# A change to a kernel

A Trainium2 kernel in raw Bass. Each change is traced through the code before it is run; then its result is given, and at the end why.

## The inputs

From the reference program:

~~~python
D_MODEL = 1024
BATCH = 1
SEQ = 512
DEPTH = 1
DEC_BATCH = 8
DEC_SEQ = 16
PAST_LEN = 512
CHUNK = 64
N_MEM = 256
EPS = 1e-6
GDN_HEADS = 4
GDN_DK = 128
GDN_DV = 128
GDN_CONV = 4
GDN_QK = GDN_HEADS * GDN_DK
GDN_V = GDN_HEADS * GDN_DV
GDN_CONV_DIM = 2 * GDN_QK + GDN_V
SC_DIM = 256
SC_GROUPS = 4
SC_CONV = 3
SB_HEADS = 4
SB_DH = 64
SB_W = SB_HEADS * SB_DH
SB_BLOCK = 128
D_MIX = GDN_V + SC_DIM + SB_W
IN_SIZES = (GDN_QK, GDN_QK, GDN_V, GDN_V, GDN_HEADS, GDN_HEADS,
            SC_DIM, SC_DIM, SC_DIM, SB_W, SB_W, SB_W)
D_IN = 2 * GDN_QK + 2 * GDN_V + 2 * GDN_HEADS + 3 * SC_DIM + 3 * SB_W
MEM_HEADS = 4
MEM_DH = 128
MEM_W = MEM_HEADS * MEM_DH
D_FF = 2816
FFN_CONV = 3
kernel_name = "hybrid_streaming_encoder_step"
F32 = jnp.float32
~~~

The reference program's inputs, by name, type and shape:

~~~text
x_prompt: float32 [1, 512, 1024]
x_sample: float32 [8, 16, 1024]
mem_prompt: float32 [1, 256, 1024]
state_gdn: float32 [1, 8, 4, 128, 128]
cache_gdn_conv: float32 [1, 8, 3, 1536]
cache_sc_conv: float32 [1, 8, 2, 256]
cache_sb_k: float32 [1, 8, 512, 4, 64]
cache_sb_v: float32 [1, 8, 512, 4, 64]
cache_mem_k: float32 [1, 8, 256, 4, 128]
cache_mem_v: float32 [1, 8, 256, 4, 128]
cache_ffn_conv: float32 [1, 8, 2, 2816]
norm_mix_g: float32 [1, 1024]
w_in: float32 [1, 1024, 3592]
gdn_conv_w: float32 [1, 4, 1536]
gdn_A_log: float32 [1, 4]
gdn_dt_bias: float32 [1, 4]
gdn_norm_g: float32 [1, 128]
sc_conv_w: float32 [1, 3, 256]
sc_norm_g: float32 [1, 256]
sb_norm_g: float32 [1, 256]
w_mix_out: float32 [1, 1024, 1024]
norm_mem_g: float32 [1, 1024]
mem_in_norm_g: float32 [1, 1024]
w_mq: float32 [1, 1024, 512]
w_mk: float32 [1, 1024, 512]
w_mv: float32 [1, 1024, 512]
mq_norm_g: float32 [1, 128]
mk_norm_g: float32 [1, 128]
w_mo: float32 [1, 512, 1024]
norm_ffn_g: float32 [1, 1024]
w_gate: float32 [1, 1024, 2816]
w_up: float32 [1, 1024, 2816]
ffn_conv_w: float32 [1, 3, 2816]
w_down: float32 [1, 2816, 1024]
~~~

## The kernel

This version passes the check below. Parts that the changes do not touch are left out, as marked.

~~~python
# ... lines 1 to 6 stand in the diff
ACT = mybir.ActivationFunctionType
AX = mybir.AxisListType
P = 128
D_MODEL, SEQ, DEC_BATCH, DEC_SEQ, PAST_LEN = 1024, 512, 8, 16, 512
KD = D_MODEL // P
TOK = SEQ + DEC_BATCH * DEC_SEQ
PT = SEQ // P
NT = TOK // P
HALF = TOK // 2
N_MEM, EPS = 256, 1e-6
HEADS, DK = 4, 128
GDN_DIM = 3 * HEADS * DK
SC_DIM, SB_W, SB_DH = 256, 256, 64
D_IN = 3592
D_FF = 2816
FT = D_FF // P
GAB = 2048
# ... lines 24 to 29 stand in the diff
BLOCK = 64
LM_RING = 10
X_PARTS = 4
SAMPLE_LEVELS = 4
LANE_SIZES = (("w8", 64), ("cacheT", 288), ("cacheS", 32), ("gmk", 128), ("gcw", 48), ("scw", 6), ("gout", 8), ("gmq", 1),
              ("dtb", 4), ("alog", 4))
# ... lines 36 to 41 left out
EARLY = 1152
# ... lines 43 to 48 left out
CQ = R3 + 16 * TOK * 4
KT = CQ + 2 * TOK * 4
YB = KT + 2 * TOK * 4
TILE = 2048
# ... lines 53 to 55 left out
def hybrid_step(nc, A, O):
    ctx = ExitStack()
    with ctx:
        at_r5 = [R5]
        def at(name, shape, offset, dt=F32):
            return nc.alloc_sbuf_tensor_at(name, shape, dt, offset=offset)
        def keep(name, shape, dt=F32):
            n = 4
            for s in shape[1:]:
                n *= s
            t = at(name, shape, at_r5[0], dt)
            at_r5[0] += (n + 31) // 32 * 32
            return t
        def sem(name):
            return ctx.enter_context(nc.semaphore(name))
        def spread(ap, axis, shape):
            return ap.unsqueeze(axis).to_broadcast(shape)
# ... lines 73 to 76 left out
        scr = [at(f"scr{n}", [P, HEADS, P], R0 + 2048 * n) for n in range(10)]
# ... lines 78 to 98 left out
        mkraw = [at(f"mkraw{n}", [P, 2, 512], R1 + 12288 + 4096 * n if n < 7 else EARLY) for n in range(DEC_BATCH)]
        kmT = [at(f"kmT{n}", [P, HEADS, N_MEM], EARLY + 4096 * n if n < 3 else R5 + 3328 + 4096 * (n - 3) if n < 5
# ... lines 101 to 103 left out
        smp_vn, smp_o = [at(f"smp{n}", [P, HEADS, P], R1 + TILE * (4 + n)) for n in range(2)]
        rsrc = [[at(f"rsrc{n}{m}", [P, HEADS, P], CQ + TILE * (2 * n + m)) for m in range(2)] for n in range(2)]
        sqG = [at(f"sqG{n}", [P, TOK], CQ + TOK * 4 * n) for n in range(2)]
# ... lines 107 to 114 stand in the diff
        wraw = [at(f"wraw{n}", [P, BLK], R2 + BLK * 4 * n) for n in range(3)]
        wlo = [at(f"wlo{n}", [P, BLK], R2 + BLK * 4 * n, F32R) for n in range(3)]
        whi_gate = at("whi_gate", [P, BLK], EARLY + 4096, F32R)
        whi = [at(f"whi{n}", [P, BLK], R2 + BLK * 4 * (3 + n), F32R) for n in range(2)]
        qkvz = at("qkvz", [P, 16, TOK], R3)
# ... lines 120 to 157 left out
        ident = keep("ident", [P, P])
        ones = keep("ones", [P, P])
# ... lines 160 to 167 left out
        own8 = keep("own8", [P, DEC_BATCH])
# ... lines 169 to 171 left out
        epsc = keep("epsc", [P, 1])
        nA = keep("nA", [P, HEADS])
# ... lines 174 to 178 left out
        gmk, gcw, scw = lane("gmk", DK), lane("gcw", 12, 4), lane("scw", 2, 3)
        gout, gmq, dtb, alog = lane("gout", 8), lane("gmq", 1), lane("dtb", HEADS), lane("alog", HEADS)
        stat = keep("stat", [P, 3, 40])
        gains = keep("gains", [P, 2, KD])
        mstat = keep("mstat", [P, 4, NT, HEADS])
        gba = keep("gba", [P, NT, 8])
# ... lines 185 to 191 stand in the diff
        etotS = keep("etotS", [P, HEADS, DEC_BATCH])
        cst = keep("cst", [P, 12, 27])
        scst = keep("scst", [P, 2, 18])
# ... lines 195 to 199 left out
        bank = [ctx.enter_context(nc.psum_tensor(f"bank{b}", [P, 512], F32)) for b in range(8)]
        bank_full = [sem(f"bank_full{b}") for b in range(8)]
        bank_free = [sem(f"bank_free{b}") for b in range(8)]
        w_loaded = [sem(f"w_loaded{n}") for n in range(3)]
# ... lines 204 to 211 stand in the diff
            "max_ready", "prob_ready", *[f"mc_loaded{n}" for n in range(DEC_BATCH)],
            *[f"mv_loaded{n}" for n in range(DEC_BATCH)], "om_hi", "qz_ready", "ffn_conv", "ffn_silu", "ahi_ready",
            "alo_ready", "out_sb", "out_mk", "out_mv", "out_rows", "out_frows", "out_pstate", "out_sstate",
            "out_y", "dve_chain", "act_chain", "pool_chain")}
        def flat(t):
            return t[:, :, :].rearrange("p a b -> p (a b)")
# ... lines 218 to 232 left out
        def tri(i):
            return uptri if i < PT else up16
# ... lines 235 to 239 left out
        use = {}
# ... lines 241 to 245 left out
        def filled(eng, key):
            b, n = use[key]
            eng.wait_ge(bank_full[b], n)
            return b
        def evacuated(eng, key):
            b, n = use[key]
            eng.wait_ge(bank_free[b], n)
# ... lines 253 to 258 left out
        def lo_cut(eng, i):
            mine = sum(on_dve(j) == on_dve(i) for j in range(i + 1))
            eng.wait_ge(s["w_lo_dve" if on_dve(i) else "w_lo_ready"], mine)
        def passed(eng, key):
            kind, what = ends[key]
            if kind == "bank":
                filled(eng, what)
            else:
                eng.wait_ge(s["kstep"], what)
# ... lines 268 to 276 left out
        B_SC, B_SX = [cols(A["w_in"], SCOL + SC_DIM * n) for n in (1, 2)]
        B_QKV = [cols(A["w_in"], 256 * n) for n in range(6)]
        B_Z = [cols(A["w_in"], 256 * n) for n in (6, 7)]
        B_SB = cols(A["w_in"], SCOL)
# ... lines 281 to 293 left out
        NI = 20
        SB_ITEMS = [("p", h, i) for h in (0, 1) for i in range(PT)] + [("s", p, None) for p in range(4)] \
            + [("p", h, i) for h in (2, 3) for i in range(PT)]
        N_S = 2 * PT
        TILES_AT = [list(range(NT)) if l < SAMPLE_LEVELS else list(range(PT)) for l in range(LEVELS)]
        GN = (4, 5, 6, 7, 0, 1, 2, 3)
        UNITS = [(name, i, c, h) for name, i in [("sC", B_SC), ("sx", B_SX)] + [(("qkv", n), b) for n, b in enumerate(B_QKV)]
                 for c in range(2) for h in range(2)]
        EVENTS = NI + DEEP
# ... lines 303 to 308 stand in the diff
        block = ctx.enter_context(nc.Block())
        @block.tensor
        def _(pe):
            T = nc.tensor
            def take(key, long=False, at=None):
                at = "long" if long else at or ring[0]
                b = rings[at][ring_at[at] % len(rings[at])]
                ring_at[at] += 1
                turns[b] += 1
                use[key] = (b, turns[b])
                if turns[b] > 1:
                    pe.wait_ge(bank_free[b], turns[b] - 1)
                return b
            def done(ins, key):
                ins.then_inc(bank_full[use[key][0]], 1)
            def step(ins, key):
                ins.then_inc(s["kstep"], 1)
# ... lines 326 to 344 left out
            def across_half(name, i, h):
# ... lines 346 to 348 left out
                for c in range(2):
                    b = take((name, c, h))
                    for k in range(KD):
                        cs = slice(c * P, (c + 1) * P)
# ... lines 353 to 359 left out
            def unit(name, i, c, h, at="bulk"):
# ... lines 361 to 363 left out
                hs, cs = slice(h * HALF, (h + 1) * HALF), slice(c * P, (c + 1) * P)
# ... lines 365 to 373 left out
            def fill():
                unit(*next(fills), at="few")
# ... lines 376 to 401 left out
            def rows_tiles(name, half, blks, left, ts):
# ... lines 403 to 405 left out
                for i in blks:
# ... lines 407 to 409 left out
                    for b, t in zip(bs, ts):
                        tt = slice(t * P, (t + 1) * P)
# ... lines 412 to 530 left out
            pe.wait_ge(s["w8_ready"], 2)
# ... lines 532 to 539 left out
            def turn_gates():
# ... lines 541 to 543 left out
                for t in range(NT):
                    ins = T.transpose(bank[b][:, 8 * t:8 * t + 8], gT[0:8, t * P:(t + 1) * P], ident[0:8, 0:8])
                done(ins, ("gates", 2))
            def turn_keys():
                for t in range(NT):
                    evacuated(pe, ("ck", 0, t))
                for hp in range(2):
                    for g, ts in enumerate(((0, 1, 2, 3), (4,))):
                        b = take(("kT", hp, g))
# ... lines 553 to 558 stand in the diff
                unit(name, i, c, h)
# ... lines 560 to 565 stand in the diff
                    for hp in range(2):
                        for g in range(2):
# ... lines 568 to 572 left out
                    turn_values(back)
                if valued is not None:
# ... lines 575 to 622 stand in the diff
                        ins = T.matmul(packed(b)[half64(g), h, :], left[half64(g), h, :], right[half64(g), h, :],
                                       start=True, stop=True)
                return ins
            def turn_vk(i):
                tt = slice(i * P, (i + 1) * P)
                for name, f0 in (("Vt", 8), ("Kt", 4)):
                    b = take((name, i))
                    for h in range(HEADS):
                        ins = T.transpose(bank[b][:, h * P:(h + 1) * P], qkvz[:, f0 + h, tt], ident[:, :])
# ... lines 632 to 722 left out
            for i in range(PT):
                tt = slice(i * P, (i + 1) * P)
# ... lines 725 to 781 left out
            def memory_rows(name, blks, part, bs, behind=lambda kk: None):
                lo_cut(pe, blks[part])
                wh, wl = wv(whi, blks[part]), wv(wlo, blks[part])
                for kk in range(4):
                    k = 4 * part + kk
                    for t in range(2):
                        o, tt = bank[bs[t]][:, :], slice(t * P, (t + 1) * P)
# ... lines 789 to 1068 left out
        def _(pool):
            G = nc.gpsimd
            chain = [0]
            def link(ins):
                chain[0] += 1
                ins.then_inc(s["pool_chain"], 1)
                pool.wait_ge(s["pool_chain"], chain[0])
# ... lines 1076 to 1082 left out
            def cut_lo(i):
                pool.wait_ge(s["w_hi_ready"], i + 1)
                G.tensor_tensor(wv(wlo, i), wv(wraw, i), wv(whi, i).bitcast(F32), ALU.subtract)\
                    .then_inc(s["w_lo_ready"], 1)
# ... lines 1087 to 1165 left out
            for h in range(HEADS):
                if h >= 2:
                    filled(pool, ("dSs", h - 2, 1))
                G.tensor_tensor(vmask[h % 2][:, :, :], spread(smp_vn[:, h, :], 1, [P, DEC_BATCH, P]),
                                spread(own8[:, :], 2, [P, DEC_BATCH, P]), ALU.mult).then_inc(s["vm_ready"], 1)
# ... lines 1171 to 1181 left out
        def _(act_e):
# ... lines 1183 to 1185 left out
            def link(ins):
                chain[0] += 1
                ins.then_inc(s["act_chain"], 1)
                e.wait_ge(s["act_chain"], chain[0])
            def cut_hi(i):
                e.wait_ge(w_loaded[i % 3], 16 * (i // 3 + 1))
                if i == B_GU[0][0]:
                    filled(e, ("ms", PT, 1))
                elif i >= 2:
                    passed(e, i - 2)
                V(wv(whi, i), wv(wraw, i), ACT.Copy).then_inc(s["w_hi_ready"], 1)
            def rstd(col, n=1, width=D_MODEL, sem="rstd_ready"):
                link(V(stat[:, 1, col:col + n], stat[:, 0, col:col + n], ACT.Ln, bias=epsc[:, :], scale=1.0 / width))
                V(stat[:, 2, col:col + n], stat[:, 1, col:col + n], ACT.Exp, scale=-0.5).then_inc(s[sem], 1)
            def hi_part(kind, n, dst):
                for g in range(2):
                    b = filled(e, (kind, n, g))
                    V(dst[:, 4 * g:4 * g + 4], quad(b), ACT.Copy).then_inc(s["h_hi_ready"], 1)
# ... lines 1204 to 1207 left out
            V(whi[0][:, BLK // 2:BLK], wraw[0][:, BLK // 2:BLK], ACT.Copy).then_inc(s["w_hi_ready"], 1)
            e.wait_ge(s["gains_loaded"], 16)
            for p in range(X_PARTS):
                e.wait_ge(s[f"x_loaded{p}"], 16)
                for k in (2 * p, 2 * p + 1):
                    V(xhi[:, k, :], xT[:, k, :], ACT.Copy, scale=gains[:, 0, k:k + 1]).then_inc(s["xhi_ready"], 1)
                if p == 3:
                    e.wait_ge(s["sqs_ready"], 2)
                V(sqx[SQX[p]][:, :, :], xT[:, 2 * p:2 * p + 2, :], ACT.Square).then_inc(s["sqx_ready"], 1)
# ... lines 1217 to 1222 left out
            V(rx[:, :], rx[:, :], ACT.Exp, scale=-0.5).then_inc(s["rx_ready"], 1)
            for k in range(KD):
                e.wait_ge(s["hf_ready"], k + 1)
                V(hhi[:, k, :], xT[:, k, :], ACT.Copy).then_inc(s["hhi_ready"], 1)
# ... lines 1227 to 1229 left out
            V(w8hi[:, :, :], w8raw[:, :, :], ACT.Copy).then_inc(s["w8_ready"], 1)
# ... lines 1231 to 1235 left out
            def gate(ct):
                e.wait_ge(s["conv_done"], ct + 3)
                V(cb[ct % 2][:, PAD:PAD + TOK], qkvz[:, ct, :], ACT.Sigmoid).then_inc(s["sig_ready"], 1)
            def conv_half(ct, key, h):
                t = cb[ct % 2]
                b = filled(e, key)
                if h == 0:
                    V(t[:, PAD:PAD + HALF], bank[b][:, 0:HALF], ACT.Copy).then_inc(bank_free[b], 1)
                    return
                V(t[:, PAD + HALF:PAD + SEQ], bank[b][:, 0:SEQ - HALF], ACT.Copy)
                V(conv_s(t)[:, :, PAD:], bank[b][:, SEQ - HALF:HALF].rearrange("p (b t) -> p b t", b=DEC_BATCH),
                  ACT.Copy).then_inc(bank_free[b], 1)
# ... lines 1248 to 1262 stand in the diff
                w = (i + 1) * P if kind == "p" else 640
                if n >= DEEP:
# ... lines 1265 to 1267 left out
                    else:
                        passed(e, ("av", n - DEEP))
                for g, (c0, c1) in enumerate(((640 - w, 640),) if kind == "p" else ((0, 512), (512, 640))):
# ... lines 1271 to 1273 left out
                    V(att_m[n % DEEP][:, c0:c1], z, ACT.Sigmoid, scale=-scale).then_inc(bank_free[b], 1)
            def sb_turned(n):
                nb = SB_ITEMS[n][2] + 1 if SB_ITEMS[n][0] == "p" else 5
                for g in range(at_banks(n)):
                    b = filled(e, ("AT", n, g))
                    w = min(4, nb - 4 * g) * P
                    V(att_t[n % DEEP][:, 512 * g:512 * g + w], bank[b][:, 0:w], ACT.Copy).then_inc(bank_free[b], 1)
            def to_sbuf_half(dst, key, h):
                b = filled(e, key)
                V(dst[:, h * HALF:(h + 1) * HALF], bank[b][:, 0:HALF], ACT.Copy).then_inc(bank_free[b], 1)
            def to_sbuf(dst, keys):
                for h in range(2):
                    to_sbuf_half(dst, keys[h], h)
            b = filled(e, ("rcol", 0))
            V(rcol[:, :], bank[b][:, 0:8 * NT].rearrange("p (t e) -> p t e", e=8)[:, :, 0], ACT.Copy).then_inc(bank_free[b], 1)
            evacuated(e, ("rcol", 0))
            for t in range(NT):
                b = filled(e, ("ck", 0, t))
                V(ckv[:, t, :], bank[b][:, :], ACT.Copy, scale=rcol[:, t:t + 1]).then_inc(bank_free[b], 1)
# ... lines 1293 to 1298 stand in the diff
                        b = filled(e, ("kT", hp, g))
                        V(kT[:, hp, c0:c0 + w], bank[b][:, 0:w], ACT.Copy).then_inc(bank_free[b], 1)
            def to_yc(hp):
                b = filled(e, ("oc", hp))
                V(yc[:, hp, 0:SEQ], bank[b][:, :], ACT.Copy).then_inc(bank_free[b], 1)
            def samples_to_yc():
                b = filled(e, ("oc", 2))
                for h2 in range(2):
                    r = slice(64 * h2, 64 * h2 + 64)
# ... lines 1308 to 1311 left out
            def values_out(n):
# ... lines 1313 to 1316 left out
                V(ovs[x % 2][:, :], bank[b][:, 0:P], ACT.Copy).then_inc(bank_free[b], 1)
            for u, (name, i, c, h) in enumerate(UNITS):
# ... lines 1319 to 1323 left out
                elif name != "sx":
                    if h == 0 and ct < 2:
                        e.wait_ge(s["conv_done"], ct + 1)
                    elif h == 0:
                        e.wait_ge(s["silu_done"], ct - 1)
# ... lines 1329 to 1331 left out
                if u in EVENT_AT:
# ... lines 1333 to 1339 left out
                    if valued == N_S - 1:
                        e.wait_ge(s["conv_done"], 2)
                        to_yc(0)
                    if back == N_S + 3:
# ... lines 1344 to 1407 stand in the diff
            for l in range(1, LEVELS - 1):
                for i in TILES_AT[l]:
                    b = filled(e, ("Y", l, i))
                    V(Xb[i][:, :, :], packed(b), ACT.Copy).then_inc(bank_free[b], 1)
                if l == 4:
                    cut_hi(B_OUT[0][0])
            upper, lower = half64(0), half64(1)
            for i in range(PT):
                b = filled(e, ("X", LEVELS - 2, i))
                V(Xb[i][upper, :, :], packed(b)[upper, :, :], ACT.Copy).then_inc(bank_free[b], 1)
            for i in range(PT):
                b = filled(e, ("Y", LEVELS - 1, i))
                V(Xb[i][lower, :, :], packed(b)[lower, :, :], ACT.Copy, scale=-1.0).then_inc(bank_free[b], 1)
# ... lines 1421 to 1432 left out
            def vn_part(i):
                b = filled(e, ("vn", i))
                V((smp_vn if i == PT else scr[8 + i % 2])[:, :, :], quad(b), ACT.Copy).then_inc(bank_free[b], 1)
            def o_part(i):
                b = filled(e, ("o", i) if i < PT else ("oT", 0))
                V(qkvz[:, 0:HEADS, i * P:(i + 1) * P], quad(b), ACT.Copy).then_inc(bank_free[b], 1)
            def group_rms(n):
                if n >= 2:
                    e.wait_ge(s["y_ready"], n - 1)
                for h in range(2):
                    b = filled(e, ("gn", n, h))
                    V(rG[n % 2][:, h * HALF:(h + 1) * HALF], bank[b][:, 0:HALF], ACT.Ln, bias=epsc[:, :],
                      scale=1.0 / (DK if GN[n] < 4 else SB_DH)).then_inc(bank_free[b], 1)
                evacuated(e, ("gn", n, 1))
                V(rG[n % 2][:, :], rG[n % 2][:, :], ACT.Exp, scale=-0.5).then_inc(s["rf_ready"], 1)
            def y_hi(n):
                e.wait_ge(s["y_ready"], n + 1)
                V(mxhi[:, GN[n], :], mixed(GN[n]), ACT.Copy).then_inc(s["yhi_ready"], 1)
# ... lines 1451 to 1453 left out
            for i in range(PT):
# ... lines 1455 to 1461 left out
                elif i == 1:
                    b = filled(e, ("o", PT))
                    V(smp_o[:, :, :], quad(b), ACT.Copy).then_inc(bank_free[b], 1)
# ... lines 1465 to 1497 left out
            for t in range(2):
# ... lines 1499 to 1503 left out
                rstd(17 + 4 * t, HEADS, DK, sem="mk_rstd")
# ... lines 1505 to 1531 left out
            def soft(i):
# ... lines 1533 to 1535 left out
                for h in range(HEADS):
                    b = filled(e, ("ms", i, h // 2)) if h % 2 == 0 else b
                    ins = V(probs[i % 2][:, h, :], bank[b][:, (h % 2) * N_MEM:(h % 2 + 1) * N_MEM], ACT.Exp,
                            bias=mstat[:, 1, i, h:h + 1], scale=mscale, accum_out=mstat[:, 2, i, h:h + 1])
# ... lines 1540 to 1626 left out
        def _(dve):
            V = nc.vector
            chain = [0]
            def link(ins):
                chain[0] += 1
                ins.then_inc(s["dve_chain"], 1)
                dve.wait_ge(s["dve_chain"], chain[0])
            def cut_lo(i):
                dve.wait_ge(s["w_hi_ready"], i + 1)
                V.tensor_tensor(wv(wlo, i), wv(wraw, i), wv(whi, i).bitcast(F32), ALU.subtract)\
                    .then_inc(s["w_lo_dve"], 1)
# ... lines 1638 to 1650 left out
            def hidden_lo(k):
                dve.wait_ge(s["hhi_ready"], k + 1)
                V.tensor_tensor(hlo[:, k, :], xT[:, k, :], hhi[:, k, :].bitcast(F32), ALU.subtract).then_inc(s["hlo_ready"], 1)
            def token_lo(k):
                dve.wait_ge(s["xhi_ready"], k + 1)
                V.scalar_tensor_tensor(out=xlo[:, k, :], in0=xT[:, k, :], scalar=gains[:, 0, k:k + 1],
                                       in1=xhi[:, k, :].bitcast(F32), op0=ALU.mult, op1=ALU.subtract).then_inc(s["xlo_ready"], 1)
# ... lines 1658 to 1670 left out
            dve.wait_ge(s["w_hi_ready"], 1)
            V.tensor_tensor(wlo[0][:, first:BLK], wraw[0][:, first:BLK], whi[0][:, first:BLK].bitcast(F32), ALU.subtract)\
                .then_inc(s["w_lo_dve"], 1)
# ... lines 1674 to 1707 left out
            for h in range(2):
                b = filled(dve, ("gates", h))
                V.tensor_copy(gT[:, h * HALF:(h + 1) * HALF], bank[b][0:8, 0:HALF]).then_inc(bank_free[b], 1)
# ... lines 1711 to 1732 left out
            def gdn_conv(ct):
                t = cb[ct % 2]
                if ct >= 2:
                    dve.wait_ge(s["silu_done"], ct - 1)
# ... lines 1737 to 1739 left out
                conv(t, qkvz[:, ct, :], gcw[:, ct, :], 4, cst[:, ct, :], 3).then_inc(s["conv_done"], 1)
            def silu(ct):
# ... lines 1742 to 1758 stand in the diff
                pads(t, cacheS[:, c, :], 2)
                for h in range(2):
                    evacuated(dve, ("sC", c, h))
                b = filled(dve, keys[0])
                V.tensor_tensor(t[:, PAD:PAD + HALF], bank[b][:, 0:HALF], scC[:, c, 0:HALF], ALU.mult)\
                    .then_inc(bank_free[b], 1)
                b = filled(dve, keys[1])
                V.tensor_tensor(t[:, PAD + HALF:PAD + SEQ], bank[b][:, 0:SEQ - HALF], scC[:, c, HALF:SEQ], ALU.mult)
# ... lines 1767 to 1771 left out
                conv(t, yb[:, c, :], scw[:, c, :], 3, scst[:, c, :], 2).then_inc(s["conv_done"], 1)
            def gate_yb(c, h):
                b = filled(dve, ("sB", c, h))
                hs = slice(h * HALF, (h + 1) * HALF)
                V.tensor_tensor(yb[:, c, hs], yb[:, c, hs], bank[b][:, 0:HALF], ALU.mult).then_inc(bank_free[b], 1)
            def weights(n):
# ... lines 1778 to 1789 left out
                mr = m[:, 640 - w:640][:, ::-1]
                link(V.tensor_tensor_scan(mr, mr, ones[:, 0:1].to_broadcast([P, w]), 1.0, ALU.mult, ALU.mult))
# ... lines 1792 to 1808 stand in the diff
                    cut_lo(i + 1)
# ... lines 1810 to 1815 stand in the diff
                    gdn_conv(ct)
                if u in EVENT_AT and EVENT_AT[u] < NI:
# ... lines 1818 to 1848 stand in the diff
            for i in range(NT):
                tt = slice(i * P, (i + 1) * P)
                if i + 1 < NT:
                    decay_part(i + 1)
                dve.wait_ge(s["small_exp"], i + 1)
                V.tensor_tensor(bege[:, i, :], bege[:, i, :], beta[:, i, :], ALU.mult)
                dve.wait_ge(s["dtu_ready"], i + 1)
                d = scr[8 + i % 2][:, :, :]
                b = filled(dve, ("qk", i))
# ... lines 1858 to 1874 stand in the diff
            def vk_part(i):
                b = filled(dve, ("Vt", i))
                slots = (smp_v, smp_kb, smp_kd) if i == PT else (scr[i % 2], scr[2 + i % 2], scr[4 + i % 2])
                if 2 <= i < PT:
                    filled(dve, ("dS", i - 2))
                V.tensor_tensor(slots[0][:, :, :], quad(b), spread(beta[:, i, :], 2, [P, HEADS, P]), ALU.mult)\
# ... lines 1881 to 1886 left out
            def turn_blocks(i):
                V.transpose(flat(Xb[i]), flat(XTb[i])).then_inc(s["xb_ready"], 1)
# ... lines 1889 to 1891 left out
            for l in range(1, LEVELS - 1):
                if l == 1:
                    gate_yb(1, 0)
                for i in TILES_AT[l]:
                    b = filled(dve, ("dX", l, i))
                    if l < last_level(i):
                        V.tensor_tensor(XTb[i][:, :, :], XTb[i][:, :, :], packed(b), ALU.subtract).then_inc(bank_free[b], 1)
# ... lines 1899 to 1970 left out
            def add_res(name, half, t):
                b = filled(dve, (name, half, t))
                c = slice(512 * half, 512 * half + 512)
                V.tensor_tensor(xres[:, t, c], xres[:, t, c], bank[b][:, :], ALU.add).then_inc(bank_free[b], 1)
# ... lines 1975 to 2176 left out
def kernel(**inputs):
# ... lines 2178 to 2184 left out
    for name, a in given.items():
        arrays[f"in_{name}"] = _np.ascontiguousarray(a)
        A[name] = nc.dram_tensor(f"in_{name}", a.shape, F32, kind="ExternalInput").ap()
# ... lines 2188 to 2197 left out
~~~

## The check

Each version is built for the chip and then run in the instruction-level simulator with its race detector on. The run must end, and the outputs must be finite and agree with the reference within bounds. A version can fail by a data race, a semaphore race, a deadlock, NaN or inf, wrong values, a read of memory that it has not written, or a refusal by the build. The simulator fills memory that was never written with NaN and refuses most reads of bytes that still belong to an earlier tile.

## Change 1, to the kernel above

~~~diff
--- before.py
+++ after.py
@@ -1,6 +1,7 @@
 import concourse.bass as bass
 from concourse import mybir
 from contextlib import ExitStack
+import math
 F32 = mybir.dt.float32
 F32R = mybir.dt.float32r
 ALU = mybir.AluOpType
@@ -24,6 +25,7 @@
 SCOL = GAB + 2 * HEADS
 CKCOL = SCOL + 3 * SC_DIM + SB_W
 PAD = 3
+RMAX = 14.0
 RING = 6
 BLK = 2048
 LEVELS = 7
@@ -107,8 +109,7 @@
         rG = [at(f"rG{n}", [P, TOK], KT + TOK * 4 * n) for n in range(2)]
         mxhi = at("mxhi", [P, KD, TOK], R3 + 4 * TOK * 4, F32R)
         mxlo = at("mxlo", [P, KD, TOK], R1, F32R)
-        sqA = [at(f"sqA{n}", [P, TOK], EARLY + 2560 * n) for n in range(2)]
-        rA = [at(f"rA{n}", [P, TOK], EARLY + 5120 + 2560 * n) for n in range(2)]
+        sqA = [at(f"sqA{n}", [P, TOK], EARLY + 2560 * n) for n in range(4)]
         gT = at("gT", [8, TOK], YB)
         sqM = [at(f"sqM{n}", [P, TOK], R3 + 30720 + 2560 * n) for n in range(2)]
         rM = [at(f"rM{n}", [P, TOK], R3 + 35840 + 2560 * n) for n in range(2)]
@@ -185,7 +186,10 @@
         beta = keep("beta", [P, NT, HEADS])
         gdec = keep("gdec", [P, NT, HEADS])
         gtmp = keep("gtmp", [P, 4, NT, HEADS])
-        gcs = keep("gcs", [P, NT, 3, HEADS])
+        gcs = keep("gcs", [P, NT, 4, HEADS])
+        lnr = keep("lnr", [P, NT, 8])
+        ratio = keep("ratio", [P, NT, HEADS])
+        gown = keep("gown", [P, HEADS, DEC_BATCH])
         kdec = keep("kdec", [P, NT, HEADS])
         bege = keep("bege", [P, NT, HEADS])
         etot = keep("etot", [P, NT, HEADS])
@@ -204,8 +208,8 @@
         s = {n: sem(n) for n in (
             "eps_ready", "ident_ready", "consts", "small_loaded", "gains_loaded", *[f"x_loaded{n}" for n in range(X_PARTS)], "ones_ready", "xhi_ready", "xlo_ready", "sqx_ready", "sqs_ready", "rx_ready",
             "hf_ready", "hhi_ready", "hlo_ready", "mrow_loaded", "memT_loaded", "mem_hi", "mem_lo", "mk_rstd", "pz_ready", "rstd_ready", "xn_ready", "h_hi_ready",
-            "w_hi_ready", "w_lo_ready", "w_lo_dve", "w8_ready", "kstep", "conv_done", "sig_ready", "silu_done", "sq_ready", "rinv_ready",
-            "l2_done", "gates", "gates_act", "rhs_ready", "dif_ready", "dt_ready", "dtu_ready", "small_exp",
+            "w_hi_ready", "w_lo_ready", "w_lo_dve", "w8_ready", "kstep", "conv_done", "sig_ready", "silu_done", "sq_ready", "sq_summed",
+            "l2_ready", "ratio_act", "ratio_ready", "decay_row", "decay_src", "beta_src", "gates", "gates_act", "dif_ready", "dt_ready", "dtu_ready", "small_exp",
             "lt_ready", "xt0_ready", "xb_ready", "xt_zero", "lb_ready", "lm_ready", "kd_ready", *[f"vc_loaded{n}" for n in range(DEC_BATCH)],
             *[f"kc_loaded{n}" for n in range(DEC_BATCH)], "yb_ready", "apart_zero", "apart_ready", "A_ready", "q_blocks", "past_ready", "st_loaded", "vm_ready", "sqf_ready", "rf_ready", "y_ready",
             "yhi_ready", "ylo_ready", "xres_loaded", "gm_loaded", "f_loaded", "qsq_ready", "qr_ready", "qm_ready",
@@ -303,6 +307,8 @@
         FIRST_EVENT = 3
         EVENT_AT = {FIRST_EVENT + e * (len(UNITS) - 1 - FIRST_EVENT) // (EVENTS - 1): e for e in range(EVENTS)}
         assert len(EVENT_AT) == EVENTS
+        SQUARE_AT = {u: c for c, u in enumerate((22, 23, 24, 25, 27, 28, 29, 30))}
+        SUMS_AT = {26: (0, 1, 2, 3), 31: (4, 5, 6, 7)}
         FILL = [(("z", n), b, c, h) for n, b in enumerate(B_Z) for c in range(2) for h in range(2)] \
             + [("sB", B_SB, c, h) for c in range(2) for h in range(2)]
         LM_ORDER = [(l, i) for l in range(1, LEVELS - 1) for i in TILES_AT[l]]
@@ -553,6 +559,19 @@
                         for j, t in enumerate(ts):
                             ins = T.transpose(bank[b][:, j * P:(j + 1) * P], ckv[:, t, hp * P:(hp + 1) * P], ident[:, :])
                         done(ins, ("kT", hp, g))
+            def square_sums(cs):
+                if cs[0] == 0:
+                    take(("l2", 0), long=True)
+                b = use[("l2", 0)][0]
+                for c in cs:
+                    pe.wait_ge(s["sq_ready"], c + 1)
+                    for t in range(NT):
+                        ins = T.matmul(bank[b][:, 8 * t + c:8 * t + c + 1], sqA[c % 4][:, t * P:(t + 1) * P], ones[:, 0:1],
+                                       start=True, stop=True)
+                if cs[-1] == 7:
+                    done(ins, ("l2", 0))
+                else:
+                    ins.then_inc(s["sq_summed"], 1)
             pe.wait_ge(s["consts"], 1)
             ring[0] = "woven"
             for u, (name, i, c, h) in enumerate(UNITS):
@@ -560,6 +579,8 @@
                 if u == 1:
                     turn_gates()
                     turn_keys()
+                if u in SUMS_AT:
+                    square_sums(SUMS_AT[u])
                 if u not in EVENT_AT:
                     continue
                 if EVENT_AT[u] == 0:
@@ -575,48 +596,42 @@
                     values(valued)
                 if scored is not None:
                     scores(scored)
-            def squares(c):
-                pe.wait_ge(s["sq_ready"], c + 1)
-                for h in range(2):
-                    b = take(("l2", c, h))
-                    done(T.matmul(bank[b][:, 0:HALF], ones[:, :], sqA[c % 2][:, h * HALF:(h + 1) * HALF],
-                                  start=True, stop=True), ("l2", c, h))
             ring[0] = "gdn"
-            for c in range(8):
-                if c % 2 == 0:
-                    fill()
-                squares(c)
-            pe.wait_ge(s["gates"], 1)
             def decay_rows(i):
                 b = take(("gcol", i))
                 T.matmul(bank[b][:, 0:4], (uptri if i < PT else up16)[:, :], gdec[:, i, :], start=True, stop=True)
+                if i == PT:
+                    T.matmul(bank[b][:, 8:8 + HEADS * DEC_BATCH], ones[:, :], flat(gown), start=True, stop=True)
                 done(T.matmul(bank[b][:, 4:8], (ones if i < PT else same16)[:, :], gdec[:, i, :],
                               start=True, stop=True), ("gcol", i))
-                pe.wait_ge(s["rhs_ready"], 2 * i + 1)
+                pe.wait_ge(s["decay_src"], i + 1)
                 b = take(("grow", i))
                 done(T.matmul(bank[b][:, :], ones[:, :], flat(rsrc[i % 2][0]), start=True, stop=True), ("grow", i))
+            def key_products(i):
+                tt = slice(i * P, (i + 1) * P)
+                for name, f0 in (("kk", 4), ("qk", 0)):
+                    b = take((name, i))
+                    for h in range(HEADS):
+                        ins = T.matmul(bank[b][:, h * P:(h + 1) * P], qkvz[:, 4 + h, tt], qkvz[:, f0 + h, tt],
+                                       start=True, stop=True)
+                    done(ins, (name, i))
+            def beta_rows(i):
+                pe.wait_ge(s["beta_src"], i + 1)
+                b = take(("brow", i))
+                done(T.matmul(bank[b][:, :], ones[:, :], flat(rsrc[i % 2][1]), start=True, stop=True), ("brow", i))
+            for n in range(3):
+                fill()
+            pe.wait_ge(s["gates"], 1)
             decay_rows(0)
             for i in range(NT):
-                tt = slice(i * P, (i + 1) * P)
                 fill()
                 if i + 1 < NT:
                     decay_rows(i + 1)
-                if i == 0:
-                    pe.wait_ge(s["l2_done"], 8)
-                b = take(("kk", i))
-                for h in range(HEADS):
-                    ins = T.matmul(bank[b][:, h * P:(h + 1) * P], qkvz[:, 4 + h, tt], qkvz[:, 4 + h, tt],
-                                   start=True, stop=True)
-                done(ins, ("kk", i))
-                b = take(("qk", i))
-                for h in range(HEADS):
-                    ins = T.matmul(bank[b][:, h * P:(h + 1) * P], qkvz[:, 4 + h, tt], qkvz[:, h, tt],
-                                   start=True, stop=True)
-                done(ins, ("qk", i))
-                pe.wait_ge(s["rhs_ready"], 2 * i + 2)
-                b = take(("brow", i))
-                done(T.matmul(bank[b][:, :], ones[:, :], flat(rsrc[i % 2][1]), start=True, stop=True), ("brow", i))
+                key_products(i)
+                beta_rows(i)
             fill()
+            fill()
+            pe.wait_ge(s["silu_done"], 12)
             def by_block(b, left, right):
                 for h in range(HEADS):
                     for g in range(2):
@@ -1248,15 +1263,13 @@
             def to_conv(ct, keys):
                 conv_half(ct, keys[0], 0)
                 conv_half(ct, keys[1], 1)
-            def l2(c):
-                for h in range(2):
-                    b = filled(e, ("l2", c, h))
-                    if c >= 2 and h == 0:
-                        e.wait_ge(s["l2_done"], c - 1)
-                    ins = V(rA[c % 2][:, h * HALF:(h + 1) * HALF], bank[b][:, 0:HALF], ACT.Ln, bias=epsc[:, :])
-                    ins.then_inc(bank_free[b], 1)
-                evacuated(e, ("l2", c, 1))
-                V(rA[c % 2][:, :], rA[c % 2][:, :], ACT.Exp, scale=-0.5).then_inc(s["rinv_ready"], 1)
+            def square(c):
+                if c == 0:
+                    passed(e, ("av", N_S + 3))
+                e.wait_ge(s["silu_done"], c + 1)
+                if c >= 4:
+                    e.wait_ge(s["sq_summed"], 1)
+                V(sqA[c % 4][:, :], qkvz[:, c, :], ACT.Square).then_inc(s["sq_ready"], 1)
             scale = SB_DH ** -0.5
             def sb_in(n):
                 kind, x, i = SB_ITEMS[n]
@@ -1293,6 +1306,9 @@
             cut_hi(B_SC)
             for c in range(2):
                 to_sbuf(cq[:, c, :], [(("cq", 0), c, h) for h in range(2)])
+            def z_out(f):
+                n, c, h = f // 4, f // 2 % 2, f % 2
+                to_sbuf_half(qkvz[:, 12 + 2 * n + c, :], (("z", n), c, h), h)
             def keys_out():
                 for hp in range(2):
                     for g, (c0, w) in enumerate(((0, SEQ), (SEQ, P))):
@@ -1344,64 +1360,75 @@
                         samples_to_yc()
                 if h == 1 and ct >= 1:
                     gate(ct - 1)
+                if u in SQUARE_AT:
+                    square(SQUARE_AT[u])
+            z_out(0)
             gate(11)
             to_yc(1)
             e.preload_act_table_set(LN_EXP)
-            def row_sources(i):
+            def decay_source(i):
+                if i >= 2:
+                    filled(e, ("grow", i - 2))
+                for h in range(HEADS):
+                    ins = V(rsrc[i % 2][0][:, h, :], tri(i)[:, :], ACT.Copy, scale=gdec[:, i, h:h + 1])
+                ins.then_inc(s["decay_row"], 1)
+            def beta_source(i):
                 if i >= 2:
                     filled(e, ("brow", i - 2))
                 for h in range(HEADS):
-                    ins = V(rsrc[i % 2][0][:, h, :], tri(i)[:, :], ACT.Copy, scale=gdec[:, i, h:h + 1])
-                ins.then_inc(s["rhs_ready"], 1)
-                for h in range(HEADS):
-                    ins = V(rsrc[i % 2][1][:, h, :], ident[:, :], ACT.Copy, scale=beta[:, i, h:h + 1])
-                ins.then_inc(s["rhs_ready"], 1)
-            def z_out(f):
-                n, c, h = f // 4, f // 2 % 2, f % 2
-                to_sbuf_half(qkvz[:, 12 + 2 * n + c, :], (("z", n), c, h), h)
-            z_out(0)
-            for c in range(8):
-                l2(c)
-                if c == 3:
-                    cut_hi(B_Z[1])
-                if c % 2 and c < 7:
-                    z_out((c + 1) // 2)
-                if c == 5:
-                    e.wait_ge(s["gates"], 1)
-                    filled(e, ("z", NI - 1, 0))
-                    row_sources(0)
-                if c == 1:
-                    evacuated(e, ("gates", 2))
-                    e.wait_ge(s["gates_act"], 1)
-                    V(gtmp[:, 0], gba[:, :, 0:4], ACT.Exp, scale=-1.0)
-                    link(V(gtmp[:, 1], gtmp[:, 3], ACT.Abs))
-                    link(V(gtmp[:, 1], gtmp[:, 1], ACT.Exp, scale=-1.0))
-                    V(gtmp[:, 1], gtmp[:, 1], ACT.Ln, bias=ones[:, 0:1])
-                    V(nA[:, :], alog[:, :], ACT.Exp).then_inc(s["gates_act"], 1)
-            cut_hi(B_SB)
+                    ins = V(rsrc[i % 2][1][:, h, :], ident[:, :], ACT.Copy, scale=ratio[:, i, h:h + 1])
+                ins.then_inc(s["beta_src"], 1)
+            evacuated(e, ("gates", 2))
+            e.wait_ge(s["gates_act"], 1)
+            V(gtmp[:, 0], gba[:, :, 0:4], ACT.Exp, scale=-1.0)
+            link(V(gtmp[:, 1], gtmp[:, 3], ACT.Abs))
+            link(V(gtmp[:, 1], gtmp[:, 1], ACT.Exp, scale=-1.0))
+            V(gtmp[:, 1], gtmp[:, 1], ACT.Ln, bias=ones[:, 0:1])
+            V(nA[:, :], alog[:, :], ACT.Exp).then_inc(s["gates_act"], 1)
+            b = filled(e, ("l2", 0))
+            V(flat(lnr), bank[b][:, 0:8 * NT], ACT.Ln, bias=epsc[:, :]).then_inc(bank_free[b], 1)
+            e.wait_ge(s["gates"], 1)
+            filled(e, ("z", NI - 1, 0))
+            decay_source(0)
+            e.wait_ge(s["l2_ready"], 1)
+            V(ratio[:, :, :], ratio[:, :, :], ACT.Exp, scale=-0.5).then_inc(s["ratio_act"], 1)
+            cut_hi(B_Z[1])
+            decay_source(1)
+            z_out(1)
+            e.wait_ge(s["ratio_ready"], 1)
+            beta_source(0)
+            beta_source(1)
+            z_out(2)
             def blocks_out(i):
                 e.wait_ge(s["lt_ready"], i + 1)
                 for g in range(2):
                     ins = V(LTb[i][half64(g), :, :], LT[i][half64(g), :, half64(g)], ACT.Copy)
                 ins.then_inc(s["lb_ready"], 1)
-            row_sources(1)
             for i in range(NT):
-                e.wait_ge(s["dif_ready"], 2 * i + 1)
+                evacuated(e, ("gcol", i))
                 V(kdec[:, i, :], gcs[:, i, 2, :], ACT.Exp)
-                V(bege[:, i, :], gcs[:, i, 0, :], ACT.Exp).then_inc(s["small_exp"], 1)
-                e.wait_ge(s["dif_ready"], 2 * i + 2)
+                V(bege[:, i, :], gcs[:, i, 3, :], ACT.Exp)
+                if i < PT:
+                    ins = V(etot[:, i, :], gcs[:, i, 1, :], ACT.Exp)
+                else:
+                    ins = V(etotS[:, :, :], etotS[:, :, :], ACT.Exp)
+                ins.then_inc(s["small_exp"], 1)
+                e.wait_ge(s["dif_ready"], i + 1)
                 V(scr[4 + i % 2][:, :, :], scr[4 + i % 2][:, :, :], ACT.Exp).then_inc(s["dt_ready"], 1)
                 if i >= 2:
                     e.wait_ge(s["lt_ready"], i - 1)
                 b = filled(e, ("grow", i))
                 V(scr[6 + i % 2][:, :, :], quad(b), ACT.Exp).then_inc(bank_free[b], 1)
                 if i + 2 < NT:
-                    row_sources(i + 2)
-                if i < 4:
-                    z_out(4 + i)
+                    decay_source(i + 2)
+                    beta_source(i + 2)
+                z_out(3 + i)
+                if i == 1:
+                    cut_hi(B_SB)
                 if i >= 1:
                     blocks_out(i - 1)
             blocks_out(PT)
+            evacuated(e, (("z", 1), 1, 1))
             for j in range(4):
                 V(qkvz[:, 12 + j, :], qkvz[:, 12 + j, :], ACT.Silu)
             e.preload_act_table_set(LN_EXP)
@@ -1742,17 +1769,6 @@
                 dve.wait_ge(s["sig_ready"], ct + 1)
                 V.tensor_tensor(qkvz[:, ct, :], qkvz[:, ct, :], cb[ct % 2][:, PAD:PAD + TOK], ALU.mult)\
                     .then_inc(s["silu_done"], 1)
-            def square(c):
-                if c < 2:
-                    passed(dve, ("av", N_S + 3))
-                    dve.wait_ge(s["silu_done"], c + 1)
-                if c >= 2:
-                    filled(dve, ("l2", c - 2, 1))
-                V.tensor_tensor(sqA[c % 2][:, :], qkvz[:, c, :], qkvz[:, c, :], ALU.mult).then_inc(s["sq_ready"], 1)
-            def unit_norm(c):
-                dve.wait_ge(s["rinv_ready"], c + 1)
-                V.scalar_tensor_tensor(out=qkvz[:, c, :], in0=qkvz[:, c, :], scalar=DK ** -0.5 if c < 4 else 1.0,
-                                       in1=rA[c % 2][:, :], op0=ALU.mult, op1=ALU.mult).then_inc(s["l2_done"], 1)
             def short_conv(c):
                 keys = [("sx", c, h) for h in range(2)]
                 t = cb[c]
@@ -1792,17 +1808,27 @@
                 V.tensor_tensor(a[:, 640 - w:640], a[:, 640 - w:640], m[:, 641 - w:641], ALU.mult)\
                     .then_inc(s["A_ready"], 1)
             def beta_decay():
-                evacuated(dve, ("gates", 2))
-                V.tensor_tensor(gtmp[:, 3], gba[:, :, 4:8], spread(dtb[:, :], 1, [P, NT, HEADS]), ALU.add)\
-                    .then_inc(s["gates_act"], 1)
                 dve.wait_ge(s["gates_act"], 2)
                 link(V.tensor_scalar(gtmp[:, 0], gtmp[:, 0], 1.0, None, ALU.add))
                 V.reciprocal(beta[:, :, :], gtmp[:, 0])
                 link(V.tensor_scalar(gtmp[:, 2], gtmp[:, 3], 0.0, None, ALU.max))
                 link(V.tensor_tensor(gtmp[:, 2], gtmp[:, 2], gtmp[:, 1], ALU.add))
-                V.scalar_tensor_tensor(out=gdec[:, :, :], in0=gtmp[:, 2], scalar=-1.0,
-                                       in1=spread(nA[:, :], 1, [P, NT, HEADS]), op0=ALU.mult, op1=ALU.mult)\
-                    .then_inc(s["gates"], 1)
+                link(V.scalar_tensor_tensor(out=gdec[:, :, :], in0=gtmp[:, 2], scalar=-1.0,
+                                            in1=spread(nA[:, :], 1, [P, NT, HEADS]), op0=ALU.mult, op1=ALU.mult))
+                V.tensor_tensor(gown[:, :, :], spread(gdec[:, PT, :], 2, [P, HEADS, DEC_BATCH]),
+                                spread(own8[:, :], 1, [P, HEADS, DEC_BATCH]), ALU.mult).then_inc(s["gates"], 1)
+            def log_norms():
+                evacuated(dve, ("l2", 0))
+                link(V.tensor_tensor(ratio[:, :, :], lnr[:, :, 4:8], lnr[:, :, 0:4], ALU.subtract))
+                V.tensor_scalar(lnr[:, :, 0:4], lnr[:, :, 0:4], -0.5, -0.5 * math.log(DK), ALU.mult, ALU.add)
+                V.tensor_scalar(lnr[:, :, 4:8], lnr[:, :, 4:8], -0.5, None, ALU.mult).then_inc(s["l2_ready"], 1)
+            def query_norm(i):
+                dve.wait_ge(s["decay_row"], i + 1)
+                dve.wait_ge(s["l2_ready"], 1)
+                for h in range(HEADS):
+                    ins = V.scalar_tensor_tensor(out=rsrc[i % 2][0][:, h, :], in0=ident[:, :], scalar=lnr[:, i, h:h + 1],
+                                                 in1=rsrc[i % 2][0][:, h, :], op0=ALU.mult, op1=ALU.add)
+                ins.then_inc(s["decay_src"], 1)
             for u, (name, i, c, h) in enumerate(UNITS):
                 ct = (u - 8) // 2
                 if c == 0 and h == 0:
@@ -1810,6 +1836,9 @@
                 if u == 1:
                     b = filled(dve, ("gates", 2))
                     V.tensor_copy(flat(gba), bank[b][:, 0:8 * NT]).then_inc(bank_free[b], 1)
+                    evacuated(dve, ("gates", 2))
+                    V.tensor_tensor(gtmp[:, 3], gba[:, :, 4:8], spread(dtb[:, :], 1, [P, NT, HEADS]), ALU.add)\
+                        .then_inc(s["gates_act"], 1)
                 if h == 1 and name == "sx":
                     short_conv(c)
                 elif h == 1 and ct >= 0:
@@ -1818,31 +1847,32 @@
                     weights(EVENT_AT[u])
                 if h == 1 and ct >= 1:
                     silu(ct - 1)
-                if u == len(UNITS) - 2:
-                    square(0)
-                    square(1)
             silu(11)
-            for c in range(8):
-                if c == 5:
-                    cut_lo(B_Z[1])
-                unit_norm(c)
-                if c + 2 < 8:
-                    square(c + 2)
-                if c == 1:
-                    beta_decay()
-            dve.wait_ge(s["l2_done"], 8)
+            beta_decay()
+            log_norms()
+            query_norm(0)
+            dve.wait_ge(s["ratio_act"], 1)
+            V.scalar_tensor_tensor(out=ratio[:, :, :], in0=ratio[:, :, :], scalar=DK ** 0.5, in1=beta[:, :, :],
+                                   op0=ALU.mult, op1=ALU.mult).then_inc(s["ratio_ready"], 1)
+            cut_lo(B_Z[1])
+            query_norm(1)
             dve.wait_ge(s["out_sb"], 64)
             passed(dve, ("av", NI - 1))
             def decay_part(i):
                 b = filled(dve, ("gcol", i))
-                V.tensor_copy(gcs[:, i, 0:2, :].rearrange("p a h -> p (a h)"), bank[b][:, 0:8]).then_inc(bank_free[b], 1)
-                evacuated(dve, ("gcol", i))
-                V.tensor_tensor(gcs[:, i, 2, :], gcs[:, i, 1, :], gcs[:, i, 0, :], ALU.subtract).then_inc(s["dif_ready"], 1)
+                link(V.tensor_tensor(gcs[:, i, 0, :], bank[b][:, 0:4], lnr[:, i, 4:8], ALU.subtract))
+                V.tensor_tensor(gcs[:, i, 3, :], bank[b][:, 0:4], lnr[:, i, 4:8], ALU.add)
+                V.tensor_tensor(gcs[:, i, 2, :], bank[b][:, 4:8], gcs[:, i, 0, :], ALU.subtract)
+                if i < PT:
+                    ins = V.tensor_copy(gcs[:, i, 1, :], bank[b][:, 4:8])
+                else:
+                    ins = V.tensor_copy(flat(etotS), bank[b][:, 8:8 + HEADS * DEC_BATCH])
+                ins.then_inc(bank_free[b], 1)
                 b = filled(dve, ("grow", i))
                 if i >= 2:
                     dve.wait_ge(s["dtu_ready"], i - 1)
                 for h in range(HEADS):
-                    ins = V.tensor_scalar(scr[4 + i % 2][:, h, :], bank[b][:, h * P:(h + 1) * P], gcs[:, i, 0, h:h + 1], 0.0,
+                    ins = V.tensor_scalar(scr[4 + i % 2][:, h, :], bank[b][:, h * P:(h + 1) * P], gcs[:, i, 0, h:h + 1], RMAX,
                                           ALU.subtract, ALU.min)
                 ins.then_inc(s["dif_ready"], 1)
             decay_part(0)
@@ -1858,17 +1888,15 @@
                 V.tensor_tensor(qkD[i][:, :, :], quad(b), d, ALU.mult).then_inc(bank_free[b], 1)
                 b = filled(dve, ("kk", i))
                 V.tensor_tensor(LT[i][:, :, :], quad(b), d, ALU.mult).then_inc(bank_free[b], 1)
+                if i + 2 < NT:
+                    query_norm(i + 2)
                 evacuated(dve, ("kk", i))
                 b = filled(dve, ("brow", i))
                 V.tensor_tensor(LT[i][:, :, :], LT[i][:, :, :], quad(b), ALU.mult).then_inc(bank_free[b], 1)
                 evacuated(dve, ("grow", i))
                 er = scr[6 + i % 2]
-                if i < PT:
-                    V.tensor_copy(etot[:, i, :], er[:, :, P - 1])
-                else:
-                    V.tensor_copy(etotS[:, :, :], er[:, :, :].rearrange("p h (b t) -> p h b t", b=DEC_BATCH)[:, :, :, DEC_SEQ - 1])
                 V.tensor_tensor(qkvz[:, 0:HEADS, tt], qkvz[:, 0:HEADS, tt], er[:, :, :], ALU.mult).then_inc(s["lt_ready"], 1)
-                if i == 0:
+                if i == 2:
                     cut_lo(B_SB)
             gate_yb(0, 0)
             gate_yb(0, 1)
~~~

### Trace

1. Hunks in order.
- `import math`, `RMAX = 14.0`.
- `sqA` goes from two to four tiles at `EARLY + 2560 * n`; `rA` is dropped.
- `gcs` gets a fourth row; `lnr`, `ratio`, `gown` are kept tiles.
- Semaphores `rinv_ready`, `l2_done`, `rhs_ready` go; `sq_summed`, `l2_ready`, `ratio_act`, `ratio_ready`, `decay_row`, `decay_src`, `beta_src` come.
- `SQUARE_AT` and `SUMS_AT` schedule squares and sums inside the unit loop.
- PE: `square_sums` uses one long bank; `decay_rows` adds a `gown` product; fills and waits are rearranged.
- ACT: `square`, split row sources, new exponentials of totals, `z_out` moved.
- DVE: `square` and `unit_norm` are removed; `log_norms`, `query_norm`, a new `decay_part` and a new position for each cut are added.

2. Algebra. After `log_norms`, `lnr[0:4]` = -0.5 ln(q²+eps) - 0.5 ln 128 = lq, and `lnr[4:8]` = lk. `query_norm` adds ident·lq to tri·gdec, so `grow` holds g_i + lq_i. `gcs[0]` = g_j - lk_j. Their difference is g_i - g_j + lq_i + lk_j, right for qk. For kk the wanted factor is rk_i·rk_j, so `brow` must carry beta·rk_i/rq'_i. `ratio` = exp(-0.5(ln k² - ln q²))·DK**0.5·beta, which is that. `gcs[2]` = total - g + lk gives a k-scaled `kdec`; `gcs[3]` = g + lk gives `bege`. q times exp(`grow`) is normalized q with decay. All agree with raw k and q.

3. Could the clip at 14 cut a valid entry? With eps 1e-6 each log norm is at most 6.91, so the sum is at most 13.82 - 2.43 = 11.39, with g_i - g_j ≤ 0. Valid entries stay unclipped. A masked entry is at most exp(14) = 1.2e6, finite; the mask line on the pool is left out, but a finite value is killed by a zero.

4. Totals. `etot` = exp(`gcs[1]`), with bank columns 4:8 from ones. For i = 4 the product ones × `gown` lands in columns 8:40, order (head, batch), 32 values, copied to flat `etotS` of the same order. ACT takes the exponential after `evacuated(e, ("gcol", i))`, which is on that copy. `gcs[1]` of tile 4 is unwritten, and tile 4 reads only rows 0, 2, 3.

5. Squares. There are 32 units. ACT square c=0 at u=22 needs `silu_done` 1 (DVE at u=11); c=3 at u=25; c=7 at u=30 needs 8, which `silu(7)` gives at u=25. PE at u=26 waits `sq_ready` 1..4, all issued by ACT at u ≤ 25. Its last matmul raises `sq_summed` to 1, and ACT at u=27 waits for it before overwriting `sqA[0]`. The Trainium skill says matmuls complete in program order, so one increment covers all twenty. PE at u=31 waits 5..8, from u=30. No cycle.

6. Does `sqA[2:4]` step on something? Formerly `rA` first wrote the bytes EARLY+5120..10240 after the loop; now `sqA[2:4]` writes them from u=24. The guard is `passed(e, ("av", N_S + 3))`, the last sample item. The owner of those bytes is in lines left out, so any use by items 12..19 cannot be excluded. The guard formerly served only the lower half.

7. The bank of `("l2", 0)`: long takes include oc0, oc2, then oc1. In a ring of two, l2 follows oc1 and reuses oc2's bank, which `samples_to_yc` frees at `back == N_S + 3`, near u=22 to 24; in a larger ring it takes an older one. oc1, freed only by `to_yc(1)`, is not hit, and oc2 and oc1 overlap in life so a ring of one is excluded. The sums use start=True with a single matmul per column, so cleared written-bits do no harm.

8. Fill count: before 4+5+1 = 10; now 3+5+2 = 10. `z_out` runs 0, 1, 2, then 3+i for i=0..4, eight in all. With a "few" ring as small as one, fill 2 waits `z_out(1)`, which needs only l2 and gates and `cut_hi(B_Z[1])`; fill 4 waits `z_out(3)`, which needs `brow` 0, issued before fill 4. It moves on.

9. Start of the decay chain. DVE: `beta_decay` raises `gates`; `log_norms` waits for ACT's Ln, which waits for l2 only. ACT: `decay_source(0)` → `decay_row` 1; `ratio` exp → `ratio_act`; `cut_hi(B_Z[1])`; `decay_source(1)` → 2. DVE: `query_norm(0)`, ratio product, `cut_lo(B_Z[1])`, `query_norm(1)`. Each wait of these two engines on each other is met by an earlier line of the other engine.

10. Loop, with gdn takes gcol0, grow0, gcol1, grow1, kk0, qk0, brow0, gcol2, grow2, and so on, the old relative order. Ring of three: brow0 would need grow1 freed by ACT i=1, behind `beta_source(2)` waiting for brow0; the old `row_sources(2)` had the identical dependency before grow1's release, so a version that ran had at least four. With four: brow0 reuses gcol1 (freed by `decay_part(1)`), gcol2 reuses grow1, brow1 reuses gcol2. DVE's new `query_norm(2)` before brow0 needs `decay_row` 3; ACT raises it after filled grow0, before its brow0 wait. Middle trip: PE `decay_rows(3)` needs `decay_src` 4 from DVE i=1, after ACT's `decay_source(3)`. Last: `query_norm(4)` at i=2 needs `decay_row` 5 from ACT i=2. Closed.

11. Removed waits. PE's wait for `l2_done` 8 covered q and k; `sq_ready` 8 now implies `silu_done` 8. Values are covered by `pe.wait_ge(s["silu_done"], 12)` before transposes. DVE rewrites q by `er` only after filled qk, and ACT's square read is ordered through l2. Weight cuts: B_SB's high cut at i=1 needs B_Z[0] finished at fill 3, issued in trip 0; fill 8 comes after DVE's low cut at i=2.

12. Same-engine hazards: the Trainium skill says that the DRAIN after every DVE op does not make a same-engine read-after-write safe. `gcs[0]` is linked before its reuse; `ratio` is linked before `lnr` is rewritten; `query_norm` waits `l2_ready`; `gdec` is linked before `gown`. ACT waits `evacuated` of `(("z", 1), 1, 1)` before Silu. Every new PSUM operand is single per instruction, on DVE or ACT. `rsrc` still starts after `filled(e, ("z", NI - 1, 0))`.

13. `own8` is a new DVE read. PE waits `consts` before the loop, and DVE follows PE, so it is ordered if `own8` precedes that increment; its writer is left out. `dtb` at u=1 follows the gates result, which depends on the same small lane load. Kept tiles grow 64+160+96+128 = 448 bytes; the total cannot be formed.

14. Weighing: the algebra, counts and bank cycle all close. The riskiest access is the upper `sqA` tiles written at u=24 and 25, closed as far as printed by the `("av", N_S + 3)` wait, followed by the `own8` read. The forecast is a pass, with doubt resting on unseen allocations.

Verdict before the run: it passes the check (chance of passing: 77 in 100).

### Result

The version passed the check.

## Why change 1 passed

A near version failed with a data race:

~~~text
RaceCondition: Single-core race (core 0)
READ(qkvz_179) without proper synchronization with prior op WRITE(qkvz_179) which is Activation instruction #283, but this READ is only synchronized with Activation instructions through #282.
Prior Instruction I-8236 : ACT Activation wait:S[bank_full0]>=17 out=[dt.float32@qkvz_179_set+9600:[[10240, 128], [1, 320]]] in=[dt.float32@bank0_set:[[512, 128], [1, 320]], 0, 1, 0] func=ActivationFunctionType.Copy  update:S[bank_free0]++1
Current Instruction I-8248 : ACT Activation out=[dt.float32@qkvz_179_set+9600:[[10240, 128], [1, 640]]] in=[dt.float32@qkvz_179_set+9600:[[10240, 128], [1, 640]], 0, 1, 0] func=ActivationFunctionType.Silu 
~~~

From that version to this one:

~~~diff
--- before.py
+++ after.py
@@ -1399,4 +1399,5 @@
             beta_source(0)
             beta_source(1)
+            z_out(2)
             def blocks_out(i):
                 e.wait_ge(s["lt_ready"], i + 1)
@@ -1422,11 +1423,11 @@
                     decay_source(i + 2)
                     beta_source(i + 2)
-                z_out(2 + i)
+                z_out(3 + i)
                 if i == 1:
                     cut_hi(B_SB)
                 if i >= 1:
                     blocks_out(i - 1)
-            z_out(2 + NT)
             blocks_out(PT)
+            evacuated(e, (("z", 1), 1, 1))
             for j in range(4):
                 V(qkvz[:, 12 + j, :], qkvz[:, 12 + j, :], ACT.Silu)
~~~

The easiest place to break is the in-place Silu of `qkvz[:, 12 + j, :]`, which reads what `z_out` copied on the same engine. `blocks_out(PT)` waits for `lt_ready` 5. DVE raises that after `evacuated(dve, ("grow", i))`, so it proves ACT only up to the last Exp from `grow`. In the old kernel `z_out(4 + i)` with `if i < 4` placed the last copy in trip 3, before that Exp, and this protected it.

The near version issued `z_out(6)` in trip 4 and `z_out(7)` after the loop, both behind that Exp. The message fits: the prior Copy I-8236 writes 320 elements at +9600 = 15 × 640, the first half of index 15, hence `z_out(6)`. Silu I-8248 reads all 640. Instruction #282, up to which the read is ordered, is likely that Exp.

Now `z_out(6)` is in trip 3, under `lt_ready`. `z_out(7)` is in trip 4, and `evacuated(e, (("z", 1), 1, 1))` waits for exactly its `bank_free`. This version without that wait was not run. The deciding rule is the one behind the message: on ScalarE, a same-engine read needs a wait that covers the write, or an explicit drain. The Trainium skill shows such stale reads for DVE and for a ScalarE accumulator output.

On a chip. No chip run of this version is shown, and a pass in the simulator leaves that open.

The trace in hindsight. Step 12 decided it, in one clause: "ACT waits `evacuated` of `(("z", 1), 1, 1)` before Silu". It did not say why `lt_ready` 5 misses the copy of trip 4. Step 14 ranked the upper `sqA` tiles as riskiest instead. Step 6 (the owner of those bytes), step 7 (long ring order, event near u=22 to 24), steps 8 and 10 (ring sizes), step 11 (the fill numbering) and step 13 (`own8`, the lane behind `dtb`) rest on left-out lines. The pass settles the doubts about the `sqA` bytes and the `own8` read for the checker only; it does not measure the ring sizes.

To carry over. When copies on an engine are moved later past a cross-engine handshake, check for each one that the wait before its same-engine reader covers that very copy, the last one included.
